# A change to a kernel

A Trainium2 kernel in raw Bass. Each change is traced through the code before it is run; then its result is given, and at the end why.

## The inputs

From the reference program:

~~~python
D_MODEL = 1024
BATCH = 1
SEQ = 256
DEPTH = 1
DEC_BATCH = 1
DEC_SEQ = 64
PAST_LEN = 128
CHUNK = 64
A_HEADS = 8
A_DK = 128
A_DV = 128
D_A = A_HEADS * A_DK
D_B = D_MODEL // 2
CONV_K = 31
N_EXPERTS = 16
N_GROUPS = 4
EXP_PER_GROUP = N_EXPERTS // N_GROUPS
TOP_K = 2
D_FF = D_MODEL
MASK_SCORE = -1.0e4
N_IN = 4 * D_A + 2 * D_B + 2 * D_MODEL
SPLITS = [D_A, 2 * D_A, 3 * D_A, 4 * D_A, 4 * D_A + D_B, 4 * D_A + 2 * D_B,
          4 * D_A + 2 * D_B + D_MODEL]
DN_ALPHA = (2 * DEPTH) ** 0.25
DN_BETA = (8 * DEPTH) ** -0.25
LN_EPS = 1e-5
kernel_name = "hgrn2_conformer_gated_moe_stream_step"
_drawn_inputs = setup_inputs
def setup_inputs(seed: int = 0) -> dict:
    key = jax.random.key(seed)
    ks = jax.random.split(key, 32)
    n = lambda i, s: jax.random.normal(ks[i], s, jnp.float32)
    return {
        "x_prompt": n(0, (BATCH, SEQ, D_MODEL)),
        "x_sample": n(1, (DEC_BATCH, DEC_SEQ, D_MODEL)),
        "state_hgrn": 0.3 * n(2, (DEPTH, DEC_BATCH, A_HEADS, A_DK, A_DV)),
        "state_conv": 0.5 * n(3, (DEPTH, DEC_BATCH, CONV_K - 1, D_B)),
        "ln_in_g": 1.0 + 0.05 * n(4, (D_MODEL,)),
        "ln_in_b": 0.05 * n(5, (D_MODEL,)),
        "w_in": n(6, (DEPTH, D_MODEL, N_IN)) * D_MODEL ** -0.5,
        "lb_logits": 0.5 * n(7, (DEPTH, D_A)),
        "hg_norm_g": 1.0 + 0.05 * n(8, (DEPTH, A_DV)),
        "w_o_a": n(9, (DEPTH, D_A, D_MODEL)) * (D_A ** -0.5 * DN_BETA),
        "conv_w": n(10, (DEPTH, CONV_K, D_B)) * CONV_K ** -0.5,
        "conv_b": 0.02 * n(11, (DEPTH, D_B)),
        "cn_g": 1.0 + 0.05 * n(12, (DEPTH, D_B)),
        "cn_b": 0.05 * n(13, (DEPTH, D_B)),
        "w_o_b": n(14, (DEPTH, D_B, D_MODEL)) * (D_B ** -0.5 * DN_BETA),
        "w_out": n(15, (DEPTH, D_MODEL, D_MODEL)) * (D_MODEL ** -0.5 * DN_BETA),
        "ln1_g": 1.0 + 0.05 * n(16, (DEPTH, D_MODEL)),
        "ln1_b": 0.05 * n(17, (DEPTH, D_MODEL)),
        "w_router": n(18, (D_MODEL, N_EXPERTS)) * D_MODEL ** -0.5,
        "router_bias": 0.01 * n(19, (N_EXPERTS,)),
        "w_gate_e": n(20, (DEPTH, N_EXPERTS, D_MODEL, D_FF)) * D_MODEL ** -0.5,
        "w_up_e": n(21, (DEPTH, N_EXPERTS, D_MODEL, D_FF)) * D_MODEL ** -0.5,
        "w_down_e": n(22, (DEPTH, N_EXPERTS, D_FF, D_MODEL)) * (D_FF ** -0.5 * DN_BETA),
        "ln2_g": 1.0 + 0.05 * n(23, (DEPTH, D_MODEL)),
        "ln2_b": 0.05 * n(24, (DEPTH, D_MODEL)),
    }
def setup_inputs(seed=0):
    import zlib
    import numpy as np
    out = dict(_drawn_inputs(seed))
    spreads = {}
    factors = {'state_hgrn': 6.875, 'hg_norm_g': 4.051, 'conv_b': 4.279, 'cn_g': 4.054, 'cn_b': 3.331}
    for name, (base, spread) in spreads.items():
        noise = np.random.default_rng([zlib.crc32(name.encode()), seed]).standard_normal(out[name].shape)
        drawn = base * np.exp(spread * noise) if base else spread * noise
        out[name] = __import__('jax').numpy.asarray(drawn.astype(out[name].dtype))
    for name, factor in factors.items():
        out[name] = (out[name] * factor).astype(out[name].dtype)
    return out
~~~

## The kernel

This version passes the check below. Parts that the changes do not touch are left out, as marked.

~~~python
from contextlib import ExitStack
import concourse.bass as bass
from concourse import mybir
F32 = mybir.dt.float32
BF16 = mybir.dt.bfloat16
I32 = mybir.dt.int32
ALU = mybir.AluOpType
ACT = mybir.ActivationFunctionType
AX_X = mybir.AxisListType.X
P = 128
D = 1024
KT = D // P
SEQ, DEC = 256, 64
T = SEQ + DEC
HEADS = 8
DB = 512
CT = DB // P
TAPS = 31
HALO = TAPS - 1
UW = HALO + SEQ + HALO + DEC
CW = UW - HALO
NE = 16
GR = 4
# ... lines 24 to 29 stand in the diff
MASK_SCORE = -1.0e4
TILES = [(0, 128), (128, 128), (256, 64)]
LV = [64, 32, 16, 8, 4, 2, 1]
XO = [0] + [256 + i * T for i in range(6)]
XW = 256 + 6 * T
COFF = {"ident": 0, "reset": 128, "tri": 128 + T, "i64": 256 + T, "i16": 320 + T, "i4": 336 + T}
CWID = 340 + T
Q0, F0, V0, G0, UA0, UB0, GA0, GB0 = 0, D, 2 * D, 3 * D, 4 * D, 4 * D + DB, 5 * D, 6 * D
# ... lines 38 to 54 left out
class Chain:
    def __init__(self, eng, sem, per=0):
        self.eng, self.sem, self.per, self.base, self.n = eng, sem, per, 0, 0
    def turn(self, i):
        self.base, self.n = (i * self.per if self.per else 0), 0
    def __call__(self, ins):
        self.n += 1
        ins.then_inc(self.sem, 1)
        self.eng.wait_ge(self.sem, self.base + self.n)
    def end(self):
        assert self.n == self.per, (self.n, self.per)
def signal(eng, ins, sem, value):
    ins.then_inc(sem, 1)
    eng.wait_ge(sem, value)
def build(nc, a, o):
    with ExitStack() as ctx:
        def sb(name, shape, dt=F32):
# ... lines 72 to 86 stand in the diff
        olb = sb("olb", [P, 8])
        utail = sb("utail", [P, CT, 2, HALO])
        stats = sb("stats", [P, 3, 2, 6])
        mv = sb("mv", [P, 3, 2])
        rstd3 = sb("rstd3", [P, 3])
        one1 = sb("one1", [P, 1])
        eps1 = sb("eps1", [P, 1])
        AR = 11950
        ar = sb("ar", [P, AR])
        ps = ctx.enter_context(nc.psum_tensor("ps", [P, 8, 512], F32))
        def carve(first, *sizes):
            out, at = [], first
            for n in sizes:
                out.append(ar[:, at:at + n])
                at += n
            assert at <= AR, at
            return out
        ident = cst[:, 0:P]
        reset = cst[:, COFF["reset"]:COFF["reset"] + T]
        tri = cst[:, COFF["tri"]:COFF["tri"] + P]
        i64 = cst[:, COFF["i64"]:COFF["i64"] + CAP]
        i16 = cst[:, COFF["i16"]:COFF["i16"] + NE]
        i4 = cst[:, COFF["i4"]:COFF["i4"] + GR]
# ... lines 110 to 120 stand in the diff
        hq, hk, hsg, hSst, hSo, hebl = two(hq), two(hk), two(hsg), two(hSst), two(hSo), two(hebl)
        hV, hkT, hAS = (v.rearrange("p (b n) -> p b n", b=3) for v in (hV, hkT, hAS))
# ... lines 123 to 131 stand in the diff
        t12 = t12f.rearrange("p (b n) -> p b n", b=2)
        cn = cnf.rearrange("p (c n) -> p c n", c=CT)
# ... lines 134 to 146 stand in the diff
        L16, S16, Z16, M16, N16, O1, O2, GT16 = (v.rearrange("p (t n) -> p t n", t=3) for v in (L16, S16, Z16, M16, N16, O1, O2, GT16))
        PS6 = PS6.rearrange("p (m s) -> p m s", s=6)
        G3 = G3.rearrange("p (t g) -> p t g", t=6)
        G4 = G4.rearrange("p (t g) -> p t g", t=6)
        rt = rt.rearrange("p (w t n) -> p w t n", w=3, t=3)
        cur = cur.rearrange("p (w t e) -> p w t e", w=3, t=3)
        flag = cnti[:, 0:1].bitcast(I32)
        const_in, mask_in, rows_in, hrows_in, gb0_in = (sem(n) for n in ("const_in", "mask_in", "rows_in", "hrows_in", "gb0_in"))
        x_in = [sem(f"x_in{t}") for t in range(3)]
        setup_done, dve_step, act_step = sem("setup_done"), sem("dve_step"), sem("act_step")
        var0, rstd0, x0_ready, x0T_done, x0T_sb = (sem(n) for n in ("var0", "rstd0", "x0_ready", "x0T_done", "x0T_sb"))
        rowsT_done, params_ready = sem("rowsT_done"), sem("params_ready")
        wu_in = [sem(f"wu_in{b}") for b in range(2)]
        u_done, sgu_ready, u_ready, conv_done, conv_step = (sem(n) for n in ("u_done", "sgu_ready", "u_ready", "conv_done", "conv_step"))
        wb_in = [sem(f"wb_in{b}") for b in range(2)]
        yb_done, mb_ready, mb_step = sem("yb_done"), sem("mb_ready"), sem("mb_step")
        wh_in = [sem(f"wh_in{b}") for b in range(2)]
        st_in = [sem(f"st_in{b}") for b in range(2)]
# ... lines 165 to 167 left out
        h = {n: sem(n) for n in names.split()}
        tailT_done, tail_sb, tail_stored = sem("tailT_done"), sem("tail_sb"), sem("tail_stored")
        cmean_done, cdiff_ready, csq_ready, cvar_done, crs_ready, cz_ready, cn_ready = (
            sem(n) for n in ("cmean_done", "cdiff_ready", "csq_ready", "cvar_done", "crs_ready", "cz_ready", "cn_ready"))
        wt_in = [sem(f"wt_in{b}") for b in range(2)]
        t_done, sgt_ready, m_ready, m_step = (sem(n) for n in ("t_done", "sgt_ready", "m_ready", "m_step"))
        wo_in = [sem(f"wo_in{b}") for b in range(2)]
        gb1_in, gb2_in, wrt_in, rb_in = (sem(n) for n in ("gb1_in", "gb2_in", "wrt_in", "rb_in"))
        mix_done, var1, rstd1, x1_ready, x1T_done, x1T_sb = (sem(n) for n in ("mix_done", "var1", "rstd1", "x1_ready", "x1T_done", "x1T_sb"))
# ... lines 177 to 183 stand in the diff
        var2, rstd2, y_ready, y_stored, norm_step, norm_act = (sem(n) for n in ("var2", "rstd2", "y_ready", "y_stored", "norm_step", "norm_act"))
        w_in, w_oa, w_ob, w_out = a["w_in"][0], a["w_o_a"][0], a["w_o_b"][0], a["w_out"][0]
        w_in_k = w_in.rearrange("(k p) n -> p k n", p=P)
# ... lines 187 to 189 left out
        su = slots[:, :, 0:2048].rearrange("p b (s k n) -> p b s k n", s=2, k=KT)
        sh = slots[:, :, :].rearrange("p b (s k n) -> p b s k n", s=4, k=KT)
        sob = slots[:, :, 0:2048].rearrange("p b (k n) -> p b k n", n=DB)
        stl = slots[:, :, 0:24 * P].rearrange("p b (k n) -> p b k n", n=P)
        so = slots[:, :, :].rearrange("p b (k n) -> p b k n", n=D)
# ... lines 195 to 197 left out
        def bcast(v, n):
            return v.rearrange("(o n) -> o n", o=1).to_broadcast([P, n])
        @block.sync
        def _(sp):
# ... lines 202 to 205 left out
            sp.dma_start(gb0[:, 0, :], bcast(a["ln_in_g"], D)).then_inc(gb0_in, 16)
            sp.dma_start(gb0[:, 1, :], bcast(a["ln_in_b"], D)).then_inc(gb0_in, 16)
            sp.dma_start(rows_a[0:TAPS, :], a["conv_w"][0]).then_inc(rows_in, 16)
# ... lines 209 to 215 left out
            def cols(first, c):
                return w_in_k[:, :, bass.ds(first + c * P, P)]
# ... lines 218 to 221 left out
            def load_head(i, b):
                c = 2 * i + b
                for s, first in enumerate((F0, Q0, G0, V0)):
                    sp.dma_start(sh[:, b, s], cols(first, c)).then_inc(wh_in[b], 16)
            def load_state(i, b):
                sp.dma_start(hSst[:, b, :], a["state_hgrn"][0, 0, bass.ds(2 * i + b, 1)].rearrange("o p n -> (o p) n")).then_inc(st_in[b], 16)
            def load_tail(i, b):
                c = 2 * i + b
# ... lines 230 to 238 stand in the diff
                    sp.wait_ge(h["v_done"], 2 * i + b - 1)
                    load_head(i, b)
                    sp.wait_ge(h["so_ready"], 2 * i + b - 1)
# ... lines 242 to 252 left out
            with sp.Fori(1, 4) as i:
# ... lines 254 to 256 left out
            for b in range(2):
                sp.wait_ge(t_done, 7 + b)
                sp.dma_start(sob[:, b], w_ob_k[:, :, b * DB:b * DB + DB]).then_inc(wb_in[b], 16)
# ... lines 260 to 290 stand in the diff
                return pe.matmul(out, lhsT, rhs, start=start, stop=stop)
            pe.wait_ge(const_in, 16)
            pe.wait_ge(rows_in, 80)
            pe.wait_ge(hrows_in, 32)
            pe.wait_ge(setup_done, 1)
            for c in range(CT):
                pe.transpose(ps[:, 7, c * 64:c * 64 + 64], rows_a[0:64, c * P:c * P + P], ident[0:64, 0:64])
            pe.transpose(ps[:, 7, 256:265], hrows_a[0:9, :], ident[0:9, 0:9]).then_inc(rowsT_done, 1)
            def to_features(src, ready, done, copied, banks):
                for t, (_, n) in enumerate(TILES):
                    pe.wait_ge(ready, t + 1)
                    for hf in range(2):
                        bank = banks[2 * t + hf]
                        if bank in banks[:2 * t + hf]:
                            pe.wait_ge(copied, banks.index(bank) + 1)
                        for k in range(4):
                            last = pe.transpose(ps[:, bank, k * P:k * P + n], src[0:n, t, (4 * hf + k) * P:(4 * hf + k + 1) * P], ident[0:n, 0:n])
                        last.then_inc(done, 1)
            to_features(x0, x0_ready, x0T_done, x0T_sb, X0_BANKS)
            def project(bank, w):
                for k in range(KT):
                    last = mm(ps[:, bank, 0:T], w[:, k, :], xT[:, k, :], k == 0, k == KT - 1)
# ... lines 313 to 329 left out
            def cur_v(i, b, first):
                if not first:
                    pe.wait_ge(h["v_sb"], 2 * i + b)
                for t, (t0, n) in enumerate(TILES):
                    for k in range(KT):
                        last = mm(ps[0:n, 3, t * P:t * P + P], xT[:, k, t0:t0 + n], sh[:, b, 3, k, :], k == 0, k == KT - 1)
                last.then_inc(h["v_done"], 1)
            def levels(i, b, t, first):
# ... lines 338 to 343 left out
                for lv in range(8):
# ... lines 345 to 352 left out
                    last = mm(ps[0:n, 4 + lv // 4, (lv % 4) * P:(lv % 4) * P + n], lo, ro, True, True)
                last.then_inc(h["a_done"], 1)
            def prev_kT(i, b, first):
# ... lines 356 to 358 left out
                for t, (t0, n) in enumerate(TILES):
                    last = pe.transpose(ps[0:n, 7, t * P:t * P + P], hkde[:, t0:t0 + n], ident)
                last.then_inc(h["kT_done"], 1)
            def prev_states(i, b):
# ... lines 363 to 365 left out
                for t, (t0, n) in enumerate(TILES):
                    last = mm(ps[:, 7, t * P:t * P + P], hkT[0:n, t, :], hV[0:n, t, :], True, True)
                last.then_inc(h["s_done"], 1)
            def prev_out(i, b, first):
# ... lines 370 to 381 left out
                mm(ps[:, 6, 256:320], hV[0:64, 2, :], hAS[0:64, 2, 0:64], False, True).then_inc(h["o_done"], 1)
            def rms(i, b):
# ... lines 384 to 386 left out
                mm(ps[:, 1, 0:T], ones, hosq, True, True).then_inc(h["rms_done"], 1)
# ... lines 388 to 414 left out
            def conv_proj(i, b):
                pe.wait_ge(wu_in[b], i * 32 + 32)
                if i:
                    pe.wait_ge(u_ready, b + 1)
# ... lines 419 to 431 left out
            conv_proj(0, 1)
            pe.wait_ge(h["osq_ready"], 8)
            pe.wait_ge(h["am_ready"], 24)
# ... lines 435 to 441 stand in the diff
                if not first:
                    pe.wait_ge(m_ready, 2 * i + b - 1)
                for s, src in enumerate((xT, xT, oT)):
                    for k in range(KT):
# ... lines 446 to 479 stand in the diff
                    for k in range(4 * b, 4 * b + 4):
                        for hf in range(2):
                            last = mm(ps[0:n, 2 * t + hf, :], mT[:, k, t0:t0 + n], so[:, b, k % 4, hf * 512:hf * 512 + 512], k == 0, k == KT - 1)
                        if k == 0:
                            for kk in range(KT):
                                mm(ps[0:n, 2 * t + kk // 4, (kk % 4) * P:(kk % 4) * P + P], xT[:, kk, t0:t0 + n], alI, False, False)
                    if b == 1:
                        last.then_inc(mix_done, 1)
            to_features(x1, x1_ready, x1T_done, x1T_sb, X1_BANKS)
            pe.wait_ge(x1T_sb, 6)
            pe.wait_ge(wrt_in, 16)
            for t, (t0, n) in enumerate(TILES):
                for k in range(KT):
                    last = mm(ps[0:n, 4, t * NE:t * NE + NE], x1T[:, k, t0:t0 + n], wrt[:, k, :], k == 0, k == KT - 1)
            last.then_inc(logit_done, 1)
            pe.wait_ge(chosen, 1)
            for t in range(3):
                for s in range(t + 1):
                    mm(ps[:, 5, t * NE:t * NE + NE], tri if s == t else ones, rt[:, 1, s, :], s == 0, s == t)
# ... lines 499 to 515 stand in the diff
                for k in range(KT):
                    for t, (_, c) in enumerate(TILES):
                        last = mm(ps[:, 4 + k // 4, (k % 4) * P:(k % 4) * P + P], x1[0:c, t, k * P:k * P + P], ePm[0:c, t, :], t == 0, t == 2)
                last.then_inc(e["eXT_done"], 1)
                for t, (_, c) in enumerate(TILES):
                    last = pe.transpose(ps[:, 6, t * P:t * P + c], eGm[0:c, t, :], ident[0:c, 0:c])
# ... lines 522 to 533 stand in the diff
                last.then_inc(e["ehT_done"], 1)
# ... lines 535 to 543 stand in the diff
                        j = 2 * t + hf
# ... lines 545 to 558 stand in the diff
            act.preload_act_table_set("natural_log_exp_and_others")
            act.wait_ge(setup_done, 1)
            def rstd_of(var, ready, ch):
# ... lines 562 to 565 left out
            rstd_of(var0, rstd0, step)
            def copy_features(dst, done, copied, banks):
                for t, (t0, n) in enumerate(TILES):
                    for hf in range(2):
                        act.wait_ge(done, 2 * t + hf + 1)
                        src = ps[:, banks[2 * t + hf], :].rearrange("p (k n) -> p k n", k=4)[:, :, 0:n]
                        signal(act, act.activation(dst[:, 4 * hf:4 * hf + 4, t0:t0 + n], src, ACT.Copy), copied, 2 * t + hf + 1)
            copy_features(xT, x0T_done, x0T_sb, X0_BANKS)
            cc = Chain(act, h["hc_act"], 6)
# ... lines 575 to 618 left out
            def tile_exp(i, b, first):
# ... lines 620 to 624 left out
                for t, (t0, c) in enumerate(TILES):
                    last = act.activation(hkde[:, t0:t0 + c], hb[:, t0:t0 + c], ACT.Exp, scale=-1.0, bias=hb[:, t0 + c - 1:t0 + c])
# ... lines 627 to 648 left out
            def store_states(i, b):
                n = 2 * i + b
                act.wait_ge(h["so_ready"], n + 1)
                for s, name in enumerate(("new_hgrn_prompt", "new_hgrn_sample")):
                    act.dma_start(o[name][0, 0, bass.ds(n, 1)].rearrange("o p n -> (o p) n"), hSo[:, s, :]).then_inc(h["so_stored"], 16)
# ... lines 654 to 684 left out
            with act.Fori(2, 4) as i:
# ... lines 686 to 690 left out
            def conv_gate(i, b):
                n = 2 * i + b
                act.wait_ge(u_done, n + 1)
                if i:
                    act.wait_ge(u_ready, b + 1)
                signal(act, act.activation(sgu[:, b, :], ps[:, 2 * b + 1, 0:T], ACT.Sigmoid), sgu_ready, n + 1)
            prev_square(3, 1, False)
            store_states(3, 1)
            pprev_rms(3, 1, False, bank=4)
# ... lines 700 to 726 stand in the diff
            act.wait_ge(cz_ready, 1)
# ... lines 728 to 737 stand in the diff
            copy_features(x1T, x1T_done, x1T_sb, X1_BANKS)
            act.wait_ge(lmax_ready, 1)
            signal(act, act.activation(L16, L16, ACT.Exp), lexp_ready, 1)
            def expert_pair(n, first):
                act.wait_ge(e["eXT_done"], n + 1)
                signal(act, act.activation(eXT[:, 0:4, :], ps[:, 4, :].rearrange("p (k n) -> p k n", k=4), ACT.Copy), e["eXT_a"], n + 1)
                act.wait_ge(e["eGT_done"], n + 1)
                signal(act, act.activation(eGT[:, :, :].rearrange("p t n -> p (t n)")[:, 0:T], ps[:, 6, 0:T], ACT.Copy), e["eGT_sb"], n + 1)
                act.wait_ge(e["group_used"], 6 * n + 2)
                signal(act, act.activation(ehs, ps[:, 0:2, :].rearrange("p b n -> p (b n)"), ACT.Silu), e["silu_ready"], n + 1)
                act.wait_ge(e["ehT_done"], n + 1)
                signal(act, act.activation(ehT[:, 0:4, :], ps[:, 4, :].rearrange("p (k n) -> p k n", k=4), ACT.Copy), e["ehT_a"], n + 1)
                act.wait_ge(e["group_used"], 6 * n + 6)
                signal(act, act.activation(eos, ps[:, 6:8, :].rearrange("p b n -> p (b n)"), ACT.Copy), e["eos_ready"], n + 1)
            with act.Fori(0, PAIRS) as p:
                expert_pair(p, False)
# ... lines 754 to 759 left out
            act.wait_ge(tail_stored, 32)
            act.wait_ge(h["so_stored"], 256)
            for t, (t0, c) in enumerate(TILES):
                act.wait_ge(y_ready, t + 1)
                dst = o["y_prompt"][0, t0:t0 + c] if t < 2 else o["y_sample"][0]
                act.dma_start(dst, yacc[0:c, t, :]).then_inc(y_stored, 16)
# ... lines 766 to 831 left out
        def _(dve):
            step = Chain(dve, dve_step)
# ... lines 834 to 841 left out
            def norm_apply(dst, src, t, n, g, b, ready, ch):
                ch(dve.tensor_scalar(dst, src, mv[0:n, t, 0:1], rstd3[0:n, t:t + 1], ALU.subtract, ALU.mult))
                ch(dve.tensor_tensor(dst, dst, g, ALU.mult))
                signal(dve, dve.tensor_tensor(dst, dst, b, ALU.add), ready, t + 1)
            for t, (_, n) in enumerate(TILES):
                dve.wait_ge(x_in[t], 16)
                norm_stats([x0[0:n, t, 0:512], x0[0:n, t, 512:1024]], t, n, step)
# ... lines 849 to 851 left out
            for t, (_, n) in enumerate(TILES):
                dve.wait_ge(rstd0, t + 1)
                norm_apply(x0[0:n, t, :], x0[0:n, t, :], t, n, gb0[0:n, 0, :], gb0[0:n, 1, :], x0_ready, step)
            dve.wait_ge(mask_in, 16)
            step(dve.tensor_copy(mask[:, :, :].rearrange("p l n -> p (l n)"), maskf))
            dve.wait_ge(rowsT_done, 1)
            step(dve.tensor_copy(vt[:, :, :].rearrange("p c n -> p (c n)"), ps[:, 7, 0:256]))
# ... lines 859 to 882 stand in the diff
            def forget_in(i, b, first):
                n = 2 * i + b
                cc.turn(n)
# ... lines 886 to 890 left out
                cc(dve.tensor_tensor(hls, hls, hw, ALU.add))
# ... lines 892 to 894 left out
                signal(dve, dve.tensor_tensor_scan(hb, reset, hls, 0.0, ALU.mult, ALU.add), h["b_ready"], n + 1)
# ... lines 896 to 989 left out
            with dve.Fori(1, 4) as i:
                head_turn((i, 0), (i - 1, 1), (i - 1, 0))
                head_turn((i, 1), (i, 0), (i - 1, 1))
            level_mask(3, 1, 0, False)
            pprev_out(3, 0)
            level_mask(3, 1, 1, False)
# ... lines 996 to 1012 stand in the diff
            step(dve.tensor_scalar(crs, ps[:, 6, 0:CW], 1.0 / DB, None, ALU.mult))
            for c in range(CT):
                ins = dve.tensor_tensor(cT[:, c, :], cT[:, c, :], crs, ALU.subtract)
# ... lines 1016 to 1027 stand in the diff
                dve.wait_ge(yb_done, d + 1)
                bc(dve.tensor_tensor(t12[:, d % 2, :], ps[:, (1, 2, 4, 5)[d % 4], 0:T], sgb[:, d, :], ALU.mult))
                signal(dve, dve.tensor_tensor(mT[:, d, :], mT[:, d, :], t12[:, d % 2, :], ALU.add), mb_ready, d + 1)
            def stats1(t, n):
                dve.wait_ge(mix_done, t + 1)
                norm_stats([ps[0:n, 2 * t, :], ps[0:n, 2 * t + 1, :]], t, n, step)
                signal(dve, dve.bn_aggr(mv[0:n, t, :], stats[0:n, t, :, :].rearrange("p s n -> p (s n)")), var1, t + 1)
            def apply1(t, n):
                dve.wait_ge(rstd1, t + 1)
                norm_apply(x1[0:n, t, :], ps[0:n, 2 * t:2 * t + 2, :].rearrange("p b n -> p (b n)"), t, n, gb1[0:n, 0, :], gb1[0:n, 1, :], x1_ready, step)
# ... lines 1038 to 1117 left out
            def expert_pair(n, p):
                picks(n, p)
                dve.wait_ge(e["eXT_done"], n + 1)
                signal(dve, dve.tensor_copy(eXT[:, 4:8, :], ps[:, 5, :].rearrange("p (k n) -> p k n", k=4)), e["eXT_b"], n + 1)
                dve.wait_ge(e["group_used"], 6 * n + 4)
                dve.wait_ge(e["silu_ready"], n + 1)
                signal(dve, dve.tensor_tensor(eh, ehs, ps[:, 2:4, :].rearrange("p b n -> p (b n)"), ALU.mult), e["eh_ready"], n + 1)
                dve.wait_ge(e["ehT_done"], n + 1)
                signal(dve, dve.tensor_copy(ehT[:, 4:8, :], ps[:, 5, :].rearrange("p (k n) -> p k n", k=4)), e["ehT_b"], n + 1)
                for t, (_, c) in enumerate(TILES):
                    for hf in range(2):
                        j = 2 * t + hf
                        dve.wait_ge(e["y_done"], 6 * n + j + 1)
                        yv = yacc[0:c, t, hf * 512:hf * 512 + 512]
                        signal(dve, dve.tensor_tensor(yv, yv, ps[0:c, 2 + j % 4, :], ALU.add), e["y_added"], 6 * n + j + 1)
            with dve.Fori(0, PAIRS) as p:
                expert_pair(p, p)
            more = dve.value_load(flag[0:1, :], min_val=0, max_val=1)
            with dve.If(more != 0):
                with dve.Fori(1, ROUNDS) as r:
                    dve.tensor_scalar(rt[:, 0], rt[:, 0], float(-CAP), None, ALU.add).then_inc(h["round"], 1)
                    with dve.Fori(0, PAIRS) as p:
                        dve.wait_ge(h["round"], r)
                        expert_pair(PAIRS * r + p, p)
            ns = Chain(dve, norm_step)
            for t, (_, n) in enumerate(TILES):
                ns(dve.scalar_tensor_tensor(yacc[0:n, t, :], x1[0:n, t, :], ALPHA, yacc[0:n, t, :], ALU.mult, ALU.add))
                norm_stats([yacc[0:n, t, 0:512], yacc[0:n, t, 512:1024]], t, n, ns)
                ins = dve.bn_aggr(mv[0:n, t, :], stats[0:n, t, :, :].rearrange("p s n -> p (s n)"))
                signal(dve, ins, var2, t + 1)
# ... lines 1148 to 1154 stand in the diff
_OUTS = [("y_prompt", (1, SEQ, D)), ("y_sample", (1, DEC, D)), ("new_hgrn_prompt", (1, 1, HEADS, P, P)), ("new_conv_prompt", (1, 1, HALO, DB)),
         ("new_hgrn_sample", (1, 1, HEADS, P, P)), ("new_conv_sample", (1, 1, HALO, DB))]
def kernel(**inputs):
    import numpy as _np
# ... lines 1159 to 1172 left out
~~~

## The check

Each version is built for the chip and then run in the instruction-level simulator with its race detector on. The run must end, and the outputs must be finite and agree with the reference within bounds. A version can fail by a data race, a semaphore race, a deadlock, NaN or inf, wrong values, a read of memory that it has not written, or a refusal by the build. The simulator fills memory that was never written with NaN and refuses most reads of bytes that still belong to an earlier tile.

## Change 1, to the kernel above

~~~diff
--- before.py
+++ after.py
@@ -24,6 +24,7 @@
 CAP = 64
 PAIRS = NE // 2
 ROUNDS = T // CAP
+RING = 4
 EPS = 1e-5
 ALPHA = 2.0 ** 0.25
 QSCALE = float(P) ** -0.5
@@ -72,15 +73,16 @@
             return ctx.enter_context(nc.sbuf_tensor(name, shape, dt))
         def sem(name):
             return ctx.enter_context(nc.semaphore(name))
-        ring = sb("ring", [P, 3, 2, 4, D])
-        slots = sb("slots", [P, 2, 4096])
+        ring = sb("ring", [P, RING, 2, 4, D])
+        slots = ring[:, RING - 1].rearrange("p b k n -> p b (k n)")
         cst = sb("cst", [P, CWID])
-        mask = sb("mask", [P, 8, P], BF16)
         ones_t = sb("ones", [P, P])
         ones = ones_t[:, :]
         xT = sb("xT", [P, KT, T])
-        oT = sb("oT", [P, KT, T])
-        cT = sb("cT", [P, CT, CW])
+        mid = sb("mid", [P, KT * T + CT * CW + 4 * P])
+        oT = mid[:, 0:KT * T].rearrange("p (k n) -> p k n", k=KT)
+        cT = mid[:, KT * T:KT * T + CT * CW].rearrange("p (c n) -> p c n", c=CT)
+        mask = mid[:, KT * T + CT * CW:].bitcast(BF16).rearrange("p (l n) -> p l n", l=8)
         vt = sb("vt", [P, CT, 64])
         hv = sb("hv", [P, 9])
         lb = sb("lb", [P, 8])
@@ -110,11 +112,9 @@
         x0f, gb0, rows_a, hrows_a, maskf = carve(0, 3 * D, 2 * D, DB, P, 8 * P)
         x0 = x0f.rearrange("p (t n) -> p t n", t=3)
         gb0 = gb0.rearrange("p (g n) -> p g n", g=2)
-        ucf, sgu_f, wcf, accf = carve(9100, 2 * UW, 2 * T, 2 * 64, 2 * CW)
-        uc = ucf.rearrange("p (b n) -> p b n", b=2)
+        ucf, sgu_f, acc, alI = carve(9100, CT * UW, 2 * T, CW, P)
+        uc = ucf.rearrange("p (b n) -> p b n", b=CT)
         sgu = sgu_f.rearrange("p (b n) -> p b n", b=2)
-        wc = wcf.rearrange("p (b n) -> p b n", b=2)
-        acc = accf.rearrange("p (b n) -> p b n", b=2)
         (hq, hk, hsg, hV, he, hw, hls, hb, hgx, heb, hqeb, hkde, hkT, hAM0, hAM1, hAS, hSA, hSst, hSo, hosq, hrs, hebl) = carve(
             0, 2 * T, 2 * T, 2 * T, 384, T, T, T, T, T, T, T, T, 384, 1024, 1024, 384, P, 2 * P, 2 * P, T, T, 4)
         two = lambda v: v.rearrange("p (b n) -> p b n", b=2)
@@ -123,9 +123,8 @@
         hAM = [v.rearrange("p (l n) -> p l n", l=8) for v in (hAM0, hAM1)]
         X = [ring[:, 0, b].rearrange("p k n -> p (k n)")[:, 0:XW] for b in range(2)]
         mTf, sgbf, sgtf, t12f, cnf, csq = carve(0, KT * T, KT * T, 2 * T, 2 * T, CT * T, CT * CW)
-        ncv, = carve(7680, 2 * DB)
-        gb1f, = carve(7680, 2 * D)
-        crs, alI = carve(11328, CW, P)
+        gb1f, ncv = carve(7680, 2 * D, 2 * DB)
+        crs = acc
         mT = mTf.rearrange("p (k n) -> p k n", k=KT)
         sgb = sgbf.rearrange("p (k n) -> p k n", k=KT)
         sgt = sgtf.rearrange("p (b n) -> p b n", b=2)
@@ -134,13 +133,12 @@
         csq = csq.rearrange("p (c n) -> p c n", c=CT)
         ncv = ncv.rearrange("p (s n) -> p s n", s=2)
         gb1 = gb1f.rearrange("p (g n) -> p g n", g=2)
-        sl = slots[:, :, :].rearrange("p b n -> p (b n)")
-        x1 = sl[:, 0:3 * D].rearrange("p (t n) -> p t n", t=3)
-        yacc = sl[:, 3 * D:6 * D].rearrange("p (t n) -> p t n", t=3)
-        gb2 = sl[:, 6 * D:8 * D].rearrange("p (g n) -> p g n", g=2)
+        x1 = mid[:, 0:3 * D].rearrange("p (t n) -> p t n", t=3)
+        g2 = mid[:, 3 * D:4 * D]
         x1T = xT
-        (eXT, ehs, eh, ehT, eos, ePm, eGm, eGT, wrt, rb, L16, S16, Z16, M16, N16, O1, O2, GT16, PS6, G3, G4, rt, cur, cnt, cnti) = carve(
-            0, KT * P, D, D, KT * P, D, 384, 384, 384, KT * NE, NE, 48, 48, 48, 48, 48, 48, 48, 48, 72, 24, 24, 144, 18, 20, 4)
+        (eXT, ehs, eh, ehT, eos, ePm, eGm, eGT, wrt, rb, L16, S16, Z16, M16, N16, O1, O2, GT16, PS6, G3, G4, rt, cur, cnt, cnti, b2, yaccf) = carve(
+            0, KT * P, D, D, KT * P, D, 384, 384, 384, KT * NE, NE, 48, 48, 48, 48, 48, 48, 48, 48, 72, 24, 24, 144, 18, 20, 4, D, 3 * D)
+        yacc = yaccf.rearrange("p (t n) -> p t n", t=3)
         eXT, ehT = (v.rearrange("p (k n) -> p k n", k=KT) for v in (eXT, ehT))
         ePm, eGm, eGT = (v.rearrange("p (t n) -> p t n", t=3) for v in (ePm, eGm, eGT))
         wrt = wrt.rearrange("p (k n) -> p k n", k=KT)
@@ -177,7 +175,7 @@
         mix_tile, var1t = sem("mix_tile"), sem("var1t")
         logit_done, route_step, lmax_ready, lexp_ready, chosen, pos_done, routed = (
             sem(n) for n in ("logit_done", "route_step", "lmax_ready", "lexp_ready", "chosen", "pos_done", "routed"))
-        group_in = [sem(f"group_in{g}") for g in range(3)]
+        group_in = [sem(f"group_in{g}") for g in range(RING)]
         names = ("group_used pick_ready eXT_done eXT_a eXT_b eGT_done eGT_sb gate_done up_done silu_ready eh_ready ehT_done ehT_a ehT_b "
                  "down_done eos_ready y_done y_added e_dve e_act")
         e = {n: sem(n) for n in names.split()}
@@ -230,9 +228,10 @@
                 sp.dma_start(stl[:, b, 0:8], cols(GA0, c)).then_inc(wt_in[b], 16)
                 sp.dma_start(stl[:, b, 8:16], cols(GB0, c)).then_inc(wt_in[b], 16)
                 sp.dma_start(stl[:, b, 16:24], w_oa_k[:, :, bass.ds(c * P, P)]).then_inc(wt_in[b], 16)
+            for b in range(2):
+                load_head(0, b)
             sp.wait_ge(x0T_done, 6)
             for b in range(2):
-                load_head(0, b)
                 load_state(0, b)
             with sp.Fori(1, 4) as i:
                 for b in range(2):
@@ -260,31 +259,32 @@
             for b in range(2):
                 sp.wait_ge(yb_done, 4 * b + 4)
                 sp.dma_start(so[:, b], w_out_k[:, 4 * b:4 * b + 4, :]).then_inc(wo_in[b], 16)
-            sp.wait_ge(cn_ready, 8)
             sp.dma_start(gb1[:, 0, :], bcast(a["ln1_g"][0], D)).then_inc(gb1_in, 16)
             sp.dma_start(gb1[:, 1, :], bcast(a["ln1_b"][0], D)).then_inc(gb1_in, 16)
             wg, wu, wd = (a[n][0].rearrange("e (s k p) n -> s p e k n", p=P, s=2) for n in ("w_gate_e", "w_up_e", "w_down_e"))
-            def load_group(p, g):
-                src = (wg, wu, wd)[g // 2][g % 2]
+            def load_group(i, g):
+                src = (wg, wu, wd)[g % 6 // 2][g % 2]
                 for m in range(2):
-                    sp.dma_start(ring[:, g % 3, m], src[:, bass.ds(2 * p + m, 1)].rearrange("p o k n -> p (o k) n")).then_inc(group_in[g % 3], 16)
-            for g in range(3):
+                    sp.dma_start(ring[:, g % RING, m], src[:, bass.ds(4 * i + 2 * (g // 6) + m, 1)].rearrange("p o k n -> p (o k) n")).then_inc(group_in[g % RING], 16)
+            for g in range(RING - 1):
                 load_group(0, g)
-            for g in range(3, 6):
-                sp.wait_ge(e["group_used"], g - 2)
+            sp.wait_ge(mix_done, 3)
+            load_group(0, 3)
+            for g in range(RING, 12):
+                sp.wait_ge(e["group_used"], g - RING + 1)
                 load_group(0, g)
-            with sp.Fori(1, PAIRS) as p:
-                for g in range(6):
-                    sp.wait_ge(e["group_used"], 6 * p + g - 2)
-                    load_group(p, g)
+            with sp.Fori(1, PAIRS // 2) as i:
+                for g in range(12):
+                    sp.wait_ge(e["group_used"], 12 * i + g - RING + 1)
+                    load_group(i, g)
             sp.wait_ge(routed, 1)
             more = sp.value_load(flag[0:1, :], min_val=0, max_val=1)
             with sp.If(more != 0):
                 with sp.Fori(1, ROUNDS) as r:
-                    with sp.Fori(0, PAIRS) as p:
-                        for g in range(6):
-                            sp.wait_ge(e["group_used"], 6 * PAIRS * r + 6 * p + g - 2)
-                            load_group(p, g)
+                    with sp.Fori(0, PAIRS // 2) as i:
+                        for g in range(12):
+                            sp.wait_ge(e["group_used"], 6 * PAIRS * r + 12 * i + g - RING + 1)
+                            load_group(i, g)
         @block.tensor
         def _(pe):
             def mm(out, lhsT, rhs, start, stop):
@@ -435,7 +435,7 @@
             mm(ps[:, 4, 0:T], ones, hosq, True, True).then_inc(h["rms_done"], 1)
             conv_proj(1, 0)
             conv_proj(1, 1)
-            pe.wait_ge(u_ready, 4)
+            pe.wait_ge(u_ready, 3)
             pe.wait_ge(h["o_out"], 8)
             def tail(i, b, first):
                 pe.wait_ge(wt_in[b], i * 48 + 48)
@@ -446,34 +446,39 @@
                         last = mm(ps[:, 3 * b + s, 0:T], stl[:, b, 8 * s + k, :], src[:, k, :], k == 0, k == KT - 1)
                 last.then_inc(t_done, 1)
             tail(0, 0, True)
+            pe.wait_ge(u_ready, 4)
             tail(0, 1, True)
-            with pe.Fori(1, 4) as i:
+            with pe.Fori(1, 3) as i:
                 tail(i, 0, False)
                 tail(i, 1, False)
-            for s in range(2):
-                pe.wait_ge(m_ready, 7 + s)
-                for c in range(CT):
-                    last = pe.transpose(ps[0:HALO, 3 * s, c * P:c * P + P], utail[:, c, s, :], ident)
-            last.then_inc(tailT_done, 1)
             pe.wait_ge(conv_done, 4)
             for c in range(CT):
                 last = mm(ps[:, 6, 0:CW], ones, cT[:, c, :], c == 0, c == CT - 1)
             last.then_inc(cmean_done, 1)
+            tail(3, 0, False)
             pe.wait_ge(csq_ready, 1)
             for c in range(CT):
                 last = mm(ps[:, 7, 0:CW], ones, csq[:, c, :], c == 0, c == CT - 1)
             last.then_inc(cvar_done, 1)
+            tail(3, 1, False)
+            pe.wait_ge(crs_ready, 1)
+            for s in range(2):
+                for c in range(CT):
+                    last = pe.transpose(ps[0:HALO, 6 + s, c * P:c * P + P], utail[:, c, s, :], ident)
+            last.then_inc(tailT_done, 1)
+            pe.wait_ge(m_ready, 7)
             pe.wait_ge(cn_ready, 8)
             for d in range(KT):
                 if d % 4 == 0:
                     pe.wait_ge(wb_in[d // 4], 16)
+                if d == 2:
+                    pe.wait_ge(m_ready, 8)
                 if d >= 4:
                     pe.wait_ge(mb_ready, d - 3)
                 for k in range(CT):
                     last = mm(ps[:, (1, 2, 4, 5)[d % 4], 0:T], sob[:, d // 4, k, (d % 4) * P:(d % 4) * P + P], cn[:, k, :], k == 0, k == CT - 1)
                 last.then_inc(yb_done, 1)
             pe.wait_ge(mb_ready, 8)
-            pe.wait_ge(tail_sb, 2)
             for b in range(2):
                 pe.wait_ge(wo_in[b], 16)
                 for t, (t0, n) in enumerate(TILES):
@@ -499,17 +504,18 @@
             for s in range(3):
                 last = mm(ps[:, 5, 3 * NE:4 * NE], ones, rt[:, 1, s, :], s == 0, s == 2)
             last.then_inc(pos_done, 1)
-            def both(bank, lhs, g, n):
+            def both(bank, lhs, g):
                 for kk in range(4):
                     k = 4 * (g % 2) + kk
                     for hf in range(2):
                         for m in range(2):
-                            last = mm(ps[64 * m:64 * m + 64, bank + hf, :], lhs[:, k, 64 * m:64 * m + 64], ring[:, g % 3, m, kk, hf * 512:hf * 512 + 512],
+                            last = mm(ps[64 * m:64 * m + 64, bank + hf, :], lhs[:, k, 64 * m:64 * m + 64], ring[:, g % RING, m, kk, hf * 512:hf * 512 + 512],
                                       k == 0, k == KT - 1)
                 return last
-            def group(g, n):
-                pe.wait_ge(group_in[g % 3], 64 * n + 32 * (g // 3) + 32)
-            def expert_pair(n, first):
+            def group(g, i):
+                pe.wait_ge(group_in[g % RING], 32 * (12 // RING) * i + 32 * (g // RING) + 32)
+            def expert_pair(i, b, first):
+                n = 2 * i + b
                 pe.wait_ge(e["pick_ready"], n + 1)
                 if not first:
                     pe.wait_ge(e["y_added"], 6 * n)
@@ -522,12 +528,9 @@
                 last.then_inc(e["eGT_done"], 1)
                 pe.wait_ge(e["eXT_a"], n + 1)
                 pe.wait_ge(e["eXT_b"], n + 1)
-                for g in range(2):
-                    group(g, n)
-                    both(0, eXT, g, n).then_inc(e["group_used"], 1)
-                for g in range(2, 4):
-                    group(g, n)
-                    both(2, eXT, g, n).then_inc(e["group_used"], 1)
+                for g in range(6 * b, 6 * b + 4):
+                    group(g, i)
+                    both(0 if g < 6 * b + 2 else 2, eXT, g).then_inc(e["group_used"], 1)
                 pe.wait_ge(e["eh_ready"], n + 1)
                 for k in range(KT):
                     last = pe.transpose(ps[:, 4 + k // 4, (k % 4) * P:(k % 4) * P + P], eh[:, k * P:k * P + P], ident)
@@ -535,9 +538,9 @@
                 pe.wait_ge(e["ehT_a"], n + 1)
                 pe.wait_ge(e["ehT_b"], n + 1)
                 pe.wait_ge(e["eGT_sb"], n + 1)
-                for g in range(4, 6):
-                    group(g, n)
-                    both(6, ehT, g, n).then_inc(e["group_used"], 1)
+                for g in range(6 * b + 4, 6 * b + 6):
+                    group(g, i)
+                    both(6, ehT, g).then_inc(e["group_used"], 1)
                 pe.wait_ge(e["eos_ready"], n + 1)
                 for t, (_, c) in enumerate(TILES):
                     for hf in range(2):
@@ -545,14 +548,17 @@
                         if j >= 4:
                             pe.wait_ge(e["y_added"], 6 * n + j - 3)
                         mm(ps[0:c, 2 + j % 4, :], eGT[:, t, 0:c], eos[:, hf * 512:hf * 512 + 512], True, True).then_inc(e["y_done"], 1)
-            expert_pair(0, True)
-            with pe.Fori(1, PAIRS) as p:
-                expert_pair(p, False)
+            expert_pair(0, 0, True)
+            expert_pair(0, 1, False)
+            with pe.Fori(1, PAIRS // 2) as i:
+                expert_pair(i, 0, False)
+                expert_pair(i, 1, False)
             more = pe.value_load(flag[0:1, :], min_val=0, max_val=1)
             with pe.If(more != 0):
                 with pe.Fori(1, ROUNDS) as r:
-                    with pe.Fori(0, PAIRS) as p:
-                        expert_pair(PAIRS * r + p, False)
+                    with pe.Fori(0, PAIRS // 2) as i:
+                        expert_pair(PAIRS // 2 * r + i, 0, False)
+                        expert_pair(PAIRS // 2 * r + i, 1, False)
         @block.scalar
         def _(act):
             step = Chain(act, act_step)
@@ -700,27 +706,23 @@
             for i in range(2):
                 for b in range(2):
                     conv_gate(i, b)
-            def tail(i, b):
+            def tail(i, b, first=False):
                 n = 2 * i + b
                 act.wait_ge(t_done, n + 1)
-                act.wait_ge(m_ready, n) if not (isinstance(n, int) and n == 0) else None
+                if not first:
+                    act.wait_ge(m_ready, n - 1)
                 signal(act, act.activation(sgt[:, b, :], ps[:, 3 * b, 0:T], ACT.Sigmoid), sgt_ready, 2 * n + 1)
                 dst = sgb[:, bass.ds(n, 1), :].rearrange("p o n -> p (o n)")
                 signal(act, act.activation(dst, ps[:, 3 * b + 1, 0:T], ACT.Sigmoid), sgt_ready, 2 * n + 2)
-            tail(0, 0)
-            tail(0, 1)
-            with act.Fori(1, 4) as i:
+            tail(0, 0, True)
+            tail(0, 1, True)
+            with act.Fori(1, 3) as i:
                 tail(i, 0)
                 tail(i, 1)
-            act.preload_act_table_set("natural_log_exp_and_others")
-            act.wait_ge(tailT_done, 1)
+            act.wait_ge(cdiff_ready, 1)
             act.wait_ge(h["so_stored"], 256)
-            for s in range(2):
-                signal(act, act.activation(ncv[0:HALO, s, :], ps[0:HALO, 3 * s, :], ACT.Copy), tail_sb, s + 1)
-                act.dma_start(o[("new_conv_prompt", "new_conv_sample")[s]][0, 0], ncv[0:HALO, s, :]).then_inc(tail_stored, 16)
-            act.wait_ge(cdiff_ready, 1)
-            act.wait_ge(tail_stored, 32)
-            signal(act, act.activation(csq, cT[:, :, :], ACT.Square), csq_ready, 1)
+            signal(act, act.activation(csq, cT, ACT.Square), csq_ready, 1)
+            tail(3, 0)
             act.wait_ge(cvar_done, 1)
             step(act.activation(crs, ps[:, 7, 0:CW], ACT.Ln, bias=eps1[:, :], scale=1.0 / DB))
             signal(act, act.activation(crs, crs, ACT.Exp, scale=-0.5), crs_ready, 1)
@@ -728,10 +730,15 @@
             for c in range(CT):
                 for s, (dst, src) in enumerate(((slice(0, SEQ), slice(0, SEQ)), (slice(SEQ, T), slice(SEQ + HALO, CW)))):
                     signal(act, act.activation(cn[:, c, dst], cT[:, c, src], ACT.Silu, scale=vt[:, c, 32:33], bias=vt[:, c, 33:34]), cn_ready, 2 * c + s + 1)
+            tail(3, 1)
+            act.wait_ge(tailT_done, 1)
+            for s in range(2):
+                signal(act, act.activation(ncv[0:HALO, s, :], ps[0:HALO, 6 + s, :], ACT.Copy), tail_sb, s + 1)
+                act.dma_start(o[("new_conv_prompt", "new_conv_sample")[s]][0, 0], ncv[0:HALO, s, :]).then_inc(tail_stored, 16)
             act.preload_act_table_set("natural_log_exp_and_others")
             act.wait_ge(mix_done, 3)
-            act.dma_start(gb2[:, 0, :], bcast(a["ln2_g"][0], D)).then_inc(gb2_in, 16)
-            act.dma_start(gb2[:, 1, :], bcast(a["ln2_b"][0], D)).then_inc(gb2_in, 16)
+            act.dma_start(g2, bcast(a["ln2_g"][0], D)).then_inc(gb2_in, 16)
+            act.dma_start(b2, bcast(a["ln2_b"][0], D)).then_inc(gb2_in, 16)
             act.dma_start(wrt, a["w_router"].rearrange("(k p) n -> p k n", p=P)).then_inc(wrt_in, 16)
             act.dma_start(rb, bcast(a["router_bias"], NE)).then_inc(rb_in, 16)
             rstd_of(var1, rstd1, step)
@@ -859,24 +866,6 @@
             step(dve.tensor_copy(hv[:, :], ps[:, 7, 256:265]))
             step(dve.tensor_tensor(lb[:, :], hv[:, 0:8], hv[:, 0:8], ALU.subtract))
             signal(dve, dve.tensor_scalar(olb[:, :], lb[:, :], -1.0, 1.0, ALU.mult, ALU.add), params_ready, 1)
-            vc = Chain(dve, conv_step, 35)
-            def conv(i, b):
-                n = 2 * i + b
-                vc.turn(n)
-                vc(dve.tensor_copy(wc[:, b, :], vt[:, n, :]))
-                vc(dve.tensor_copy(uc[:, b, HALO + SEQ:2 * HALO + SEQ], wc[:, b, 34:64]))
-                dve.wait_ge(sgu_ready, n + 1)
-                vc(dve.tensor_tensor(uc[:, b, HALO:HALO + SEQ], ps[:, 2 * b, 0:SEQ], sgu[:, b, 0:SEQ], ALU.mult))
-                signal(dve, dve.tensor_tensor(uc[:, b, 2 * HALO + SEQ:UW], ps[:, 2 * b, SEQ:T], sgu[:, b, SEQ:T], ALU.mult), u_ready, n + 1)
-                vc(dve.tensor_copy(utail[:, n, 0, :], uc[:, b, SEQ:SEQ + HALO]))
-                vc(dve.tensor_copy(utail[:, n, 1, :], uc[:, b, UW - HALO:UW]))
-                vc(dve.tensor_scalar(acc[:, b, :], uc[:, b, 0:CW], wc[:, b, 0:1], wc[:, b, 31:32], ALU.mult, ALU.add))
-                for j in range(1, TAPS):
-                    if j < TAPS - 1:
-                        vc(dve.scalar_tensor_tensor(acc[:, b, :], uc[:, b, j:j + CW], wc[:, b, j:j + 1], acc[:, b, :], ALU.mult, ALU.add))
-                signal(dve, dve.scalar_tensor_tensor(cT[:, n, :], uc[:, b, TAPS - 1:TAPS - 1 + CW], wc[:, b, TAPS - 1:TAPS], acc[:, b, :], ALU.mult, ALU.add),
-                       conv_done, n + 1)
-                vc.end()
             dve.wait_ge(x0T_done, 6)
             cc = Chain(dve, h["hc_dve"], 15)
             pc = Chain(dve, h["hp_dve"], 1)
@@ -996,17 +985,36 @@
             level_mask(3, 1, 2, False)
             prev_final(3, 1, False)
             pprev_out(3, 1)
-            step(dve.memset(uc[:, :, 0:HALO], 0.0))
-            tc = Chain(dve, m_step, 1)
+            vc = Chain(dve, conv_step)
+            def conv_gate(c):
+                b = c % 2
+                vc(dve.tensor_copy(uc[:, c, HALO + SEQ:2 * HALO + SEQ], vt[:, c, 34:64]))
+                dve.wait_ge(sgu_ready, c + 1)
+                vc(dve.tensor_tensor(uc[:, c, HALO:HALO + SEQ], ps[:, 2 * b, 0:SEQ], sgu[:, b, 0:SEQ], ALU.mult))
+                signal(dve, dve.tensor_tensor(uc[:, c, 2 * HALO + SEQ:UW], ps[:, 2 * b, SEQ:T], sgu[:, b, SEQ:T], ALU.mult), u_ready, c + 1)
+            def conv_taps(c):
+                vc(dve.tensor_copy(utail[:, c, 0, :], uc[:, c, SEQ:SEQ + HALO]))
+                vc(dve.tensor_copy(utail[:, c, 1, :], uc[:, c, UW - HALO:UW]))
+                vc(dve.tensor_scalar(acc, uc[:, c, 0:CW], vt[:, c, 0:1], vt[:, c, 31:32], ALU.mult, ALU.add))
+                for j in range(1, TAPS - 1):
+                    vc(dve.scalar_tensor_tensor(acc, uc[:, c, j:j + CW], vt[:, c, j:j + 1], acc, ALU.mult, ALU.add))
+                signal(dve, dve.scalar_tensor_tensor(cT[:, c, :], uc[:, c, TAPS - 1:TAPS - 1 + CW], vt[:, c, TAPS - 1:TAPS], acc, ALU.mult, ALU.add),
+                       conv_done, c + 1)
             def tail(i, b):
                 n = 2 * i + b
                 dve.wait_ge(sgt_ready, 2 * n + 2)
                 signal(dve, dve.tensor_tensor(mT[:, bass.ds(n, 1), :].rearrange("p o n -> p (o n)"), ps[:, 3 * b + 2, 0:T], sgt[:, b, :], ALU.mult), m_ready, n + 1)
-            conv(0, 0)
-            conv(0, 1)
-            conv(1, 0)
-            conv(1, 1)
-            with dve.Fori(0, 4) as i:
+            conv_gate(0)
+            conv_taps(0)
+            conv_gate(1)
+            conv_gate(2)
+            conv_taps(1)
+            conv_gate(3)
+            conv_taps(2)
+            tail(0, 0)
+            conv_taps(3)
+            tail(0, 1)
+            with dve.Fori(1, 3) as i:
                 tail(i, 0)
                 tail(i, 1)
             dve.wait_ge(cmean_done, 1)
@@ -1016,12 +1024,14 @@
                 if c < CT - 1:
                     step(ins)
             signal(dve, ins, cdiff_ready, 1)
+            tail(3, 0)
             dve.wait_ge(crs_ready, 1)
             for c in range(CT):
                 ins = dve.tensor_tensor(cT[:, c, :], cT[:, c, :], crs, ALU.mult)
                 if c < CT - 1:
                     step(ins)
             signal(dve, ins, cz_ready, 1)
+            tail(3, 1)
             step(dve.tensor_scalar(alI, ident, ALPHA, None, ALU.mult))
             bc = Chain(dve, mb_step)
             for d in range(KT):
@@ -1148,7 +1158,7 @@
             dve.wait_ge(gb2_in, 32)
             for t, (_, n) in enumerate(TILES):
                 dve.wait_ge(rstd2, t + 1)
-                norm_apply(yacc[0:n, t, :], yacc[0:n, t, :], t, n, gb2[0:n, 0, :], gb2[0:n, 1, :], y_ready, ns)
+                norm_apply(yacc[0:n, t, :], yacc[0:n, t, :], t, n, g2[0:n, :], b2[0:n, :], y_ready, ns)
 _INS = ["x_prompt", "x_sample", "state_hgrn", "state_conv", "ln_in_g", "ln_in_b", "w_in", "lb_logits", "hg_norm_g", "w_o_a",
         "conv_w", "conv_b", "cn_g", "cn_b", "w_o_b", "w_out", "ln1_g", "ln1_b", "w_router", "router_bias", "w_gate_e",
         "w_up_e", "w_down_e", "ln2_g", "ln2_b"]
~~~

### Trace

1. The hunks in order.
- `RING = 4`: a constant.
- Buffers: `ring` has four entries and `slots` becomes `ring[:, 3]`. `mid` holds `oT`, `cT` and `mask`.
- Arena: `uc` has four chunks at 9100; `acc` and `alI` follow; `wc` goes.
- Arena: `gb1f, ncv` at 7680; `crs = acc`.
- `x1`, `g2` move into `mid`; `b2`, `yaccf` go to the end of the expert carve.
- `group_in`: four semaphores.
- SP: `load_head(0, b)` earlier; the wait `cn_ready, 8` goes; groups run 12 per two pairs.
- PE: `u_ready` 4 becomes 3 before `tail(0, 0)`; tails and column statistics interleave; tail transposes go to banks 6 and 7; `expert_pair` takes `(i, b)`.
- ACT: tails reordered, `ncv` copied later, `g2`/`b2` loaded.
- DVE: `conv` is split into `conv_gate` and `conv_taps`; the `memset` of `uc` goes; the final norm uses `g2`, `b2`.

2. Space. Old `ring` is 3·2·4·1024·4 = 98304 bytes and old `slots` 32768. New `ring` is 131072, the same sum. `mid` is 2560 + 1400 + 512 words, and 512 words are the 1024 bf16 of `mask`. No growth there.

3. Arena ends. `uc` takes 4·380 = 1520 words, 9100–10620; `sgu` to 11260; `acc` (350) to 11610; `alI` to 11738. The expert carve: five 1024 blocks = 5120, three 384 = 6272, `wrt` 6400, `rb` 6416, eight 48s 6800, 72 → 6872, 48 → 6920, 144 → 7064, 42 → 7106. So `b2` is 7106–8130 and `yacc` 8130–11202. All lie below 11950.

4. Ring counts. `group` waits `32 * 3 * i + 32 * (g // 4) + 32`. For i=0, g=0: 32; g=4: 64; g=11: 96. For i=1, g=0: 128. Each load adds 2·16, and each slot is loaded three times per i, so the values match. SP reuse: g=4 waits `group_used` ≥ 1, the release of group 0; i=1, g=0 waits 9, the release of group 8, which held slot 0. Does group 3 overwrite `so` in `ring[:, 3]` too early? `sp.wait_ge(mix_done, 3)` closes that. With rounds, PE's i = 4r + i' and SP's offset 48r agree.

5. Early `load_head`. It writes `sh`, now `ring[:, 3]`. `X` is in `ring[:, 0]`, and no printed access touches slot 3 before. Closed on the printed lines.

6. Who writes each column of `uc` before the taps read it? `conv_gate(c)` writes `HALO + SEQ:2 * HALO + SEQ` (286–316), `HALO:HALO + SEQ` (30–286) and `2 * HALO + SEQ:UW` (316–380). Columns 0–30 are left. The removed line `step(dve.memset(uc[:, :, 0:HALO], 0.0))` was their writer, and no added line replaces it.

7. Could another view have filled those bytes? Chunk 0's columns 0–30 are arena words 9100–9130. The opening carve ends at 3072 + 2048 + 512 + 128 + 1024 = 6784. The head carve ends at 8964. The `mTf` carve is 2560 + 2560 + 640 + 640 + 1280 + 1400 = 9080. None reaches 9100. `gb1` (7680–9728) does, but its DMA follows `yb_done`, long after the convolution. The GpSimd block is left out, yet the passing code zeroed these columns on DVE just before use. On the printed lines they are unwritten.

8. The first read: `conv_taps(0)` issues `dve.tensor_scalar(acc, uc[:, c, 0:CW], ...)`, columns 0–350, including 0–30. This follows `conv_gate(0)` directly, before any later hazard. Each tap j < 30 reads some of these columns again. The bytes are simulator NaN fill.

9. The `u_ready` weakening. Which banks does `tail(0, 0)` write? `ps[:, 3 * b + s, 0:T]` with b=0: banks 0, 1, 2. DVE's `conv_gate(3)` has b = 1 and reads `ps[:, 2 * b, ...]`, bank 2, before raising `u_ready` to 4. DVE order is gate 2 (`u_ready` 3), all of `conv_taps(1)`, then gate 3. PE may start after 3 and write bank 2 while chunk 3's projection waits to be read. `h["o_out"], 8` and `wt_in` are no acknowledgement from gate 3. The Trainium skill's PSUM page says the hardware does not arbitrate a bank touched by two engines. This is a second fault, an unordered overwrite. The later `u_ready, 4` protects only `tail(0, 1)` on banks 3–5.

10. Gate/taps waits otherwise. ACT's gate for chunk 2 waits `u_ready` 1, and for chunk 3 waits 2; both are raised by DVE without needing the tails. `sgu[:, 0]` for chunk 2 is written only after gate 0 read it. No cycle.

11. Tail semaphores. PE `tail(1, 0)` waits `m_ready` 1; `tail(2, 1)` waits 4; `tail(3, 0)` waits 5; `tail(3, 1)` waits 6. DVE raises 6 before it waits on `cmean_done`, 7 after `cdiff_ready`, 8 after `cz_ready`. PE's `csq_ready` comes from ACT after `cdiff_ready` and before ACT's `tail(3, 0)`. ACT's `cvar_done` follows PE `tail(3, 0)`, which needs only `m_ready` 5. No deadlock. Transposes into banks 6 and 7 wait `crs_ready`, after ACT's read of bank 7; bank 6's mean read precedes `cdiff_ready`, on which that chain rests.

12. `crs = acc`: `acc`'s last read is `conv_taps(3)`, ahead of `crs` on DVE. `ncv` (9728–10752) overlaps `uc` and `sgu`, but ACT writes it after `tailT_done`, when the convolution is over. The load of `gb1` follows `yb_done` 8, reached after `cn_ready` 8, so dropping that wait costs nothing.

13. `b2` against `gb1`. `b2` is 7106–8130 and `gb1` 7680–9728, overlapping in 450 words. ACT issues `act.dma_start(b2, ...)` right after `mix_done` 3, ahead of `rstd_of(var1, ...)`. DVE's `apply1` waits `rstd1` and then multiplies by `gb1[0:n, 0, :]`. Nothing holds the DMA until those reads, so the ln1 gain can become the ln2 bias: a third fault, another unordered overwrite. `yacc` overlaps too, but its first writer is not in the printed lines.

14. `g2` in `mid` 3072–4096 covers the rest of `cT` and the start of `mask`; both are dead by `mix_done` 3, which rests on `mb_ready` 8 and `cn_ready` 8. `x1` over `oT` and `cT` follows the same chain. Closed.

15. Weighing. Three faults stand: the unwritten halo (steps 6–8), bank 2 (step 9) and `b2` over `gb1` (step 13). The halo read is met first in run order, in `conv_taps(0)`, on every schedule, before gate 2 even lets the bank-2 overwrite begin. The forecast is a failure by reading memory never written. The races are the next candidates, should the NaN read not stop the run; a report of NaN is the other wording of the same cause.

Verdict before the run: it reads memory that it has not written, or goes out of bounds (chance of passing: 3 in 100).

### Result

The version failed with a data race.

~~~text
PsumBankConflict: PSUM bank conflict (core 0): DVE READ(ps) and the earlier PE WRITE(ps) both use PSUM bank 2, partitions 0-31, and nothing orders them: the earlier instruction is PE instruction #774 and engine DVE is only synchronized with PE instructions through #757.
Prior Instruction I-1091 :  PE Matmult out=[dt.float32@ps_set+1024:[[4096, 128], [1, 320]]] in=[dt.float32@mid_set:[[4472, 128], [1, 320]], dt.float32@ring_set+26624:[[32768, 128], [1, 128]]] start_tensor_calc=True stop_tensor_calc=False tile_size=(128, 128) tile_position=(0, 0) 
Current Instruction I-4292 : DVE TensorTensor wait:S[sgu_ready]>=4 out=[dt.float32@ar_set+10270:[[11950, 128], [1, 256]]] in=[dt.float32@ps_set+1024:[[4096, 128], [1, 256]], dt.float32@ar_set+10940:[[11950, 128], [1, 256]]] op=AluOpType.mult  update:S[conv_step]++1
~~~

## Trying a fix

Step 9 found it: PE #774, into bank 2 with `ring` weights, is `tail(0, 0)` unordered with DVE's gate 3 read (`sgu_ready` 4; DVE knows PE through #757). PE must await `u_ready` 4. Steps 6 and 13, and `yacc` over stored `ncv`, need mending too.

~~~diff
--- before.py
+++ after.py
@@ -124,5 +124,6 @@
         X = [ring[:, 0, b].rearrange("p k n -> p (k n)")[:, 0:XW] for b in range(2)]
         mTf, sgbf, sgtf, t12f, cnf, csq = carve(0, KT * T, KT * T, 2 * T, 2 * T, CT * T, CT * CW)
-        gb1f, ncv = carve(7680, 2 * D, 2 * DB)
+        gb1f, = carve(3 * D, 2 * D)
+        ncv, = carve(9728, 2 * DB)
         crs = acc
         mT = mTf.rearrange("p (k n) -> p k n", k=KT)
@@ -260,4 +261,5 @@
                 sp.wait_ge(yb_done, 4 * b + 4)
                 sp.dma_start(so[:, b], w_out_k[:, 4 * b:4 * b + 4, :]).then_inc(wo_in[b], 16)
+            sp.wait_ge(mb_ready, 8)
             sp.dma_start(gb1[:, 0, :], bcast(a["ln1_g"][0], D)).then_inc(gb1_in, 16)
             sp.dma_start(gb1[:, 1, :], bcast(a["ln1_b"][0], D)).then_inc(gb1_in, 16)
@@ -436,5 +438,5 @@
             conv_proj(1, 0)
             conv_proj(1, 1)
-            pe.wait_ge(u_ready, 3)
+            pe.wait_ge(u_ready, 4)
             pe.wait_ge(h["o_out"], 8)
             def tail(i, b, first):
@@ -447,5 +449,4 @@
                 last.then_inc(t_done, 1)
             tail(0, 0, True)
-            pe.wait_ge(u_ready, 4)
             tail(0, 1, True)
             with pe.Fori(1, 3) as i:
@@ -480,4 +481,5 @@
                 last.then_inc(yb_done, 1)
             pe.wait_ge(mb_ready, 8)
+            pe.wait_ge(tail_stored, 32)
             for b in range(2):
                 pe.wait_ge(wo_in[b], 16)
@@ -986,4 +988,5 @@
             prev_final(3, 1, False)
             pprev_out(3, 1)
+            step(dve.memset(uc[:, :, 0:HALO], 0.0))
             vc = Chain(dve, conv_step)
             def conv_gate(c):
~~~

Gate 3 releases bank 2 before `tail(0, 0)`, without needing a tail. The halo is zeroed. `gb1` at 3072–5120 reuses `sgb`, dead at `mb_ready` 8, and misses `b2` and `yacc`; `ehT` and `eos` come after `apply1`. `tail_stored` 32 precedes `mix_done`, and the old `yacc` over `so` implies a writer after it. No new wait closes a cycle. Left-out users of the moved views and the activation tables remain the risk. Chance of passing: 77 in 100.

The patched version passed the check.

The run bears out the `u_ready` wait, and the race is cured (the patched version was not run on a chip). In `tail(0, 0)` only bank 2 needed it: a wait before `s == 2` would let banks 0 and 1 start at 3, an overlap given up. The `gb1` load and the ring loads behind it now wait for `mb_ready` 8 as well. "Steps 6 and 13" "need mending" claims too much for step 6: it, like `yacc`'s first writer, rests on left-out lines. No run tested those hunks alone.

## Why change 1 failed

A wait on a consumer's count frees only the banks whose reads, on whatever engine, are ordered before that count. At `u_ready` 3 banks 0 and 1 are free, but bank 2 still holds chunk 3's projection, which only 4 releases. In the earlier kernel `pe.wait_ge(u_ready, 4)` stood before the whole tail.

A chip could be harmed: nothing keeps PE's `start` matmul from overwriting an unread projection, and by the Trainium skill's PSUM page two engines in the same bank and 32-partition quadrant at once raise a collision error.

The trace in hindsight. Step 9 found the reported pair, but steps 8 and 15 ranked an unwritten halo above it as certain on every schedule. Step 6 rightly saw that `step(dve.memset(uc[:, :, 0:HALO], 0.0))` is removed and that no added line replaces it, but that does not make it the only possible writer. Step 7 noted that the GpSimd block was left out and step 8 still declared the bytes unwritten; the printed lines supported a question there, not a certainty. The first run stopped at the race in `conv_gate(3)`, after `conv_taps(0)` on DVE and before any output was compared. It reported no unwritten read, but that does not show what those columns held. The patched version adds the `memset` again, so its pass does not settle whether it was needed. Both accesses of the bank 2 race, and the lowered wait between them, were printed, so it deserved the first rank.

Step 13's fault, `b2` over 450 words of `gb1`, was never reported: the first run stopped earlier. The patched version moves `gb1` to 3072–5120, away from `b2` at 7106, so it does not have it.

To carry over. When a PE wait on a consumer's count is lowered, list every PSUM bank the released block writes, find the last read of each on any engine in the new order, and see that the count comes after it. A hazard printed on both sides should outrank an absence inferred while a block is left out.
